# A change to a kernel

A Trainium2 kernel in Tile. Each change is traced through the code before it is run; then its result is given, and at the end why.

## The inputs

From the reference program:

~~~python
D_MODEL = 1024
BATCH = 1
SEQ = 256
DEPTH = 1
N_MEM = 256
ATTN_HEADS = 8
HEAD_DIM = 64
D_ATTN = ATTN_HEADS * HEAD_DIM
D_CONV = D_MODEL - D_ATTN
CONV_WIDTH = 31
Q_BLOCK = 128
MEM_HEADS = 4
MEM_HEAD_DIM = D_MODEL // MEM_HEADS
N_GROUPS = 4
EXPERTS_PER_GROUP = 8
N_EXPERTS = N_GROUPS * EXPERTS_PER_GROUP
TOP_K_IN_GROUP = 2
D_EXPERT = D_MODEL // 2
EPS = 1e-6
OFF_Q = 0
OFF_K = OFF_Q + D_ATTN
OFF_V = OFF_K + D_ATTN
OFF_F = OFF_V + D_ATTN
OFF_C = OFF_F + ATTN_HEADS
D_IN = OFF_C + 2 * D_CONV
HG_HEADS = 8
HG_DK = 128
HG_DV = 128
HG_WIDTH = HG_HEADS * HG_DK
HG_VWIDTH = HG_HEADS * HG_DV
HG_CHUNK = 64
NSA_HEADS = 16
NSA_KV = 4
NSA_GROUP = NSA_HEADS // NSA_KV
NSA_DH = 64
NSA_WIDTH = NSA_HEADS * NSA_DH
NSA_KVW = NSA_KV * NSA_DH
CMP_LEN = 32
CMP_STRIDE = 16
CMP_HIDDEN = 256
SEL_BLOCK = 64
SEL_TOPK = 16
WINDOW = 512
Q_BLOCK_2 = 64
ROPE_THETA = 500000.0
ROPE_DIM = NSA_DH // 4
D_FF = 4 * D_MODEL
PLE_DIM = 256
NEG = -1e30
N_IN = int(sum(IN_SIZES))
def setup_inputs(seed=0):
    out = dict(first_inputs(seed))
    for name, value in second_inputs(seed + 1).items():
        if name != "x":
            out[name + "_2"] = value
    return out
def setup_inputs(seed=0):
    import zlib
    import numpy as np
    out = dict(_drawn_inputs(seed))
    spreads = {}
    factors = {'b_dw': 2.804,
     'conv_ln_b': 3.82,
     'norm_mem_g': 4.055,
     'mem_norm_g': 4.771,
     'b_route_group': 21.56,
     'b_route_expert': 36.922,
     'cmp_pe_k_2': 8.0,
     'b_glu': 2.862,
     'norm_ffn_g': 8.0}
    for name, (base, spread) in spreads.items():
        noise = np.random.default_rng([zlib.crc32(name.encode()), seed]).standard_normal(out[name].shape)
        drawn = base * np.exp(spread * noise) if base else spread * noise
        out[name] = jnp.asarray(drawn.astype(out[name].dtype))
    for name, factor in factors.items():
        out[name] = (out[name] * factor).astype(out[name].dtype)
    return out
~~~

## The kernel

This version passes the check below. Parts that the changes do not touch are left out, as marked.

~~~python
from contextlib import ExitStack
import numpy as np
import concourse.bass as bass
import concourse.tile as tile
from concourse import mybir
F32 = mybir.dt.float32
F32R = mybir.dt.float32r
I32 = mybir.dt.int32
AF = mybir.ActivationFunctionType
OP = mybir.AluOpType
AX = mybir.AxisListType
PSUM = bass.MemoryType.PSUM
S = 256
D = 1024
# ... lines 15 to 17 left out
NE = 32
# ... lines 19 to 22 left out
WARM = (5, 6, 0, 4, 8, (0, 2, 2, 2), 2, 4)
# ... lines 24 to 29 left out
NHV = 2
# ... lines 31 to 33 left out
def _consts():
    p = np.arange(128)
    parts = {}
# ... lines 37 to 40 left out
    parts["iota1"] = np.tile(np.arange(32.0) + 1, (128, 1))
    parts["back8"] = np.tile(np.arange(8.0) - 99, (128, 1))
# ... lines 43 to 59 left out
    return parts, np.concatenate(lv, axis=1).astype(np.float32), e8
# ... lines 61 to 69 left out
def _vec_parts(a):
# ... lines 71 to 74 left out
    return {
# ... lines 76 to 87 left out
        "norm_pre_mix": _cols(a["norm_pre_mix_2"][0]),
# ... lines 89 to 94 left out
def host_arrays(a):
    c, lv, e8 = _consts()
    coff, _ = _layout(c)
    v = _vec_parts(a)
    voff, _ = _layout(v)
    g = lambda n: np.ascontiguousarray(np.asarray(a[n]))
    arr = {
# ... lines 102 to 106 left out
        "w_gate": g("w_gate")[0], "w_up": g("w_up")[0], "w_down": g("w_down")[0],
# ... lines 108 to 113 left out
    for n in ("w_in", "w_branch_a", "w_branch_b", "w_out", "cmp_wk1", "cmp_wk2", "cmp_wv1", "cmp_wv2",
              "w_up", "w_down", "w_ple", "w_ple_gate"):
# ... lines 116 to 120 left out
class B:
    def __init__(self, tc, A, out, coff, voff, taps=None):
        self.tc, self.nc, self.A, self.out = tc, tc.nc, A, out
        self.coff, self.voff, self.taps = coff, voff, taps or {}
        self.ahead = AHEAD
        self.trtag = "tr"
        self.holdq = []
        self.junk = lambda: self.sm.tile([128, 512], F32, name="junk")
# ... lines 129 to 131 left out
    def cst(self, k, rows=128):
        o, n = self.coff[k]
        t, o = (self.cs0, o) if o < 256 else (self.cs, o - 256)
# ... lines 135 to 140 left out
    def wload(self, ap, kc, n, ring=None, pairs=False):
        t = ring.tile([128, 2048], F32, name="w") if ring else self.ring.tile([128, self.RW], F32, name="w")
        v = t[:, :kc * n].rearrange("p (k n) -> p k n", k=kc)
        if pairs:
            for i in range(2):
                r = slice(64 * i, 64 * i + 64)
# ... lines 147 to 151 left out
    def wsplit(self, raw, kc, n):
        hs, ls = [], []
        step = self.RW // 2 // n
        for j in range(0, kc, step):
            g = min(step, kc - j)
            h = self.hl.tile([128, self.RW // 2], F32R, name="wh")
            l = self.hl.tile([128, self.RW // 2], F32R, name="wl")
            hv = h[:, :g * n].rearrange("p (k n) -> p k n", k=g)
            lv = l[:, :g * n].rearrange("p (k n) -> p k n", k=g)
            with ExitStack() as order:
                held = self.holdq.pop(0) if self.holdq else ()
                for i in held:
                    order.enter_context(self.tc.issue_after(i.ins))
                self.nc.scalar.copy(hv, raw[:, j:j + g, :])
                self.nc.vector.tensor_tensor(lv, raw[:, j:j + g, :], hv.bitcast(F32), op=OP.subtract)
            hs += [hv[:, i, :] for i in range(g)]
            ls += [lv[:, i, :] for i in range(g)]
        return hs, ls
    def wchunk(self, ap, kc, n, ring=None, pairs=False):
        with self.tc.high_priority(offset=self.ahead):
            return self.wsplit(self.wload(ap, kc, n, ring, pairs), kc, n)
    def mm(self, out, lhsT, rhs, start, stop):
        return self.nc.tensor.matmul(out, lhsT, rhs, start=start, stop=stop, skip_group_check=True)
    def dense_nat(self, xT, w, K, c0, n, evac, halves=2, ring=None, pairs=False):
        xh, xl = xT
        KC = K // 128
        ps = [self.pmm.tile([128, 512], F32, name="mm") for _ in range(halves)]
        for kg in range(0, KC, 4):
            g = min(4, KC - kg)
            wh, wl = self.wchunk(w[kg * 128:(kg + g) * 128, c0:c0 + n], g, n, ring, pairs)
            for h in range(halves):
                for k in range(g):
                    a = xh(kg + k)[:, h * 128:(h + 1) * 128]
                    b = xl(kg + k)[:, h * 128:(h + 1) * 128]
                    first, last = kg + k == 0, kg + k == KC - 1
                    self.mm(ps[h][:, :n], a, wh[k], first, False)
                    self.mm(ps[h][:, :n], a, wl[k], False, False)
                    self.mm(ps[h][:, :n], b, wh[k], False, last)
        for h in range(halves):
            evac(h, ps[h][:, :n])
    def dense_T(self, xT, w, K, c0, n, starts, evac, cuts=(4, 4)):
        xh, xl = xT
        KC = K // 128
        ps = [self.pmm.tile([128, 2, 256], F32, name="mm") for _ in range((len(starts) + 1) // 2)]
        kg = 0
        for g in cuts:
            wh, wl = self.wchunk(w[kg * 128:(kg + g) * 128, c0:c0 + n], g, n)
            for i, s in enumerate(starts):
                for k in range(g):
                    o = ps[i // 2][:, i % 2, :]
                    first, last = kg + k == 0 and i % 2 == 0, kg + k == KC - 1
                    self.mm(o, wh[k][:, s:s + 128], xh(kg + k), first, False)
                    self.mm(o, wl[k][:, s:s + 128], xh(kg + k), False, False)
                    self.mm(o, wh[k][:, s:s + 128], xl(kg + k), False, last)
            kg += g
        for i in range(len(starts)):
            evac(i, ps[i // 2][:, i % 2, :])
    def sq(self, src, acc, junk=None):
        return self.nc.scalar.activation(self.junk() if junk is None else junk, src, AF.Square, scale=1.0 / 32, accum_out=acc)
    def rfin(self, acc, r, eps=EPS):
        ms = self.sm.tile([128, 1], F32, name="ms", bufs=4)
        self.nc.vector.tensor_scalar(ms, acc[:, 0:1], acc[:, 1:2], eps, op0=OP.add, op1=OP.add)
        return self.nc.gpsimd.tensor_tensor(r, ms, self.mhalf, op=OP.pow)
    def split_out(self, ps, hv, lv, g=None):
        nc = self.nc
        if g is None:
            return nc.scalar.copy(hv, ps), nc.vector.tensor_tensor(lv, ps, hv.bitcast(F32), op=OP.subtract)
        return (nc.scalar.activation(hv, ps, AF.Copy, scale=g),
                nc.vector.scalar_tensor_tensor(lv, ps, g, hv.bitcast(F32), op0=OP.mult, op1=OP.subtract))
    def parts(self, pool, C=8, tag=None):
        t = [[pool.tile([128, 4, S], F32R, name=n + str(i), tag=tag or n + str(i)) for i in range((C + 3) // 4)]
# ... lines 223 to 234 stand in the diff
                    self.nc.tensor.transpose(ps[:, i, hf * 128:(hf + 1) * 128],
                                             x[hf][:, (c + i) * 128:(c + i + 1) * 128], self.cst("ident"))
            with self.urgent():
                for i in range(2):
                    self.evacs.append(self.split_out(ps[:, i, :], h(c + i), l(c + i), g[:, c + i:c + i + 1]))
        return out
    def scaled(self, out, x, r, engines):
        n = x.shape[-1] // 2
        for c, e in enumerate(engines):
            s = slice(c * n, (c + 1) * n)
            if e == "A":
                self.nc.scalar.activation(out[:, s], x[:, s], AF.Copy, scale=r)
            else:
                E = self.nc.vector if e == "V" else self.nc.gpsimd
                E.tensor_scalar(out[:, s], x[:, s], r, None, op0=OP.mult)
    def tr_parts(self, nat, out, g=None, pool=None):
        h, l = out
        for c in range(0, 8, 2):
            ps = pool.tile([128, 2, S], F32, name="mm") if pool else \
                self.ptr.tile([128, 2, S], F32, name="tr", tag=self.trtag)
# ... lines 255 to 260 left out
    def sigmoid(self, out, x, hb=0.0):
        self.nc.scalar.activation(out, x, AF.Tanh, bias=hb, scale=0.5)
        self.nc.gpsimd.tensor_scalar(out, out, 0.5, 0.5, op0=OP.mult, op1=OP.add)
    def silu2(self, out, x, t=None):
        t = out if t is None else t
        self.nc.scalar.activation(t, x, AF.Tanh, scale=0.5)
        self.nc.vector.scalar_tensor_tensor(out, t, 1.0, x, op0=OP.add, op1=OP.mult)
    def exps(self, sc, P, n, nm, sm, r=None):
        nc = self.nc
        H = sc.shape[1]
        nc.vector.tensor_reduce(nm, sc, AX.X, OP.max, negate=True)
        if r is not None:
            nc.vector.tensor_scalar(nm, nm, r, None, op0=OP.mult)
        for i in range(H):
            nc.scalar.activation(P[:, i, :], sc[:, i, :], AF.Exp, bias=nm[:, i:i + 1], scale=1.0 if r is None else r,
                                 accum_out=sm[:, i:i + 1])
    def build(self, upto=99):
        tc, nc, A = self.tc, self.nc, self.A
        with ExitStack() as ctx:
            E = ctx.enter_context
            cp = E(tc.tile_pool(name="cp", bufs=1))
            self.RW = 2080
            self.ring = E(tc.tile_pool(name="ring", bufs=4))
            self.hl = E(tc.tile_pool(name="hl", bufs=3))
            self.X = X = cp.tile([128, 2, D], F32, name="X")
            self.cs0 = cp.tile([128, 256], F32, name="cs0")
            self.cs = cp.tile([128, A["cst"].shape[1] - 256], F32, name="cs")
# ... lines 288 to 290 left out
            with tc.high_priority(offset=100000):
                for h in range(2):
                    nc.sync.dma_start(X[:, h, :], A["x"][h * 128:(h + 1) * 128])
# ... lines 294 to 297 left out
            self.ss = cp.tile([128, 2, 2], F32, name="ss")
# ... lines 299 to 308 left out
            self.s2 = cp.tile([128, 2, 2], F32, name="s2")
            self.r1 = cp.tile([128, 2], F32, name="r1")
            self.moe_plan()
            with tc.tile_pool(name="pmm", bufs=4, space=PSUM) as self.pmm:
# ... lines 313 to 316 left out
        nc, A = self.nc, self.A
        V = nc.vector
# ... lines 319 to 327 left out
        V.tensor_tensor(mx, lb, lm, op=OP.add)
        V.reciprocal(mx, mx)
        V.tensor_tensor(lb, lb, mx, op=OP.mult)
        V.tensor_scalar(lm, lb, -0.5, 0.5, op0=OP.mult, op1=OP.add)
        V.tensor_tensor(lb, lb, lm, op=OP.add)
    def block1(self):
        tc, nc, A = self.tc, self.nc, self.A
        V = nc.vector
        with tc.tile_pool(name="sm1", bufs=1) as self.sm, tc.tile_pool(name="b1", bufs=1) as b1, \
                tc.tile_pool(name="ptr", bufs=2, space=PSUM) as self.ptr, \
                tc.tile_pool(name="pat", bufs=1, space=PSUM) as self.pat:
            X = self.X
            early = tc.tile_pool(name="b1e", bufs=1, side="right")
            be = early.__enter__()
            self.junk = lambda: be.tile([128, 512], F32, name="junk")
            lower, upper = ExitStack(), ExitStack()
            b1y = lower.enter_context(tc.tile_pool(name="b1y", bufs=1))
            bt = upper.enter_context(tc.tile_pool(name="b1t", bufs=1))
            keys = ExitStack()
# ... lines 347 to 350 left out
            with tc.high_priority(offset=100000):
# ... lines 352 to 357 left out
                self.busy(z0[:, :128], z0, WARM[4])
                j1 = be.tile([128, 512], F32, name="junk1")
                for h, c in halves:
                    x, a = X[:, h, c * 512:(c + 1) * 512], self.ss[:, h, c:c + 1]
                    if h:
                        V.tensor_tensor_reduce(j1, x, x, 1.0 / 1024, 0.0, OP.mult, OP.add, a)
                    else:
                        self.sq(x, a)
                for h in range(2):
                    self.rfin(self.ss[:, h, :], self.rx[:, h:h + 1])
            rX = [self.rx[:, h:h + 1] for h in range(2)]
            xn = bk.tile([128, 2, D], F32, name="mX")
            with self.urgent():
                for h in range(2):
                    self.scaled(xn[:, h, :], X[:, h, :], rX[h], ENG[0])
            xT = self.norm_T([xn[:, 0, :], xn[:, 1, :]], "norm_mix_g", self.parts(b1x))
            self.holdq = [[], self.evacs[1], self.evacs[3], self.evacs[5]]
            sg = be.tile([128, 4, S], F32, name="sg", tag="t4a")
# ... lines 376 to 470 left out
                        sc = self.ptr.tile([128, 2, kb], F32, name="tr")
# ... lines 472 to 481 left out
                        pt = self.ptr.tile([128, 384], F32, name="tr")
# ... lines 483 to 509 left out
            mu = self.pmm.tile([128, S], F32, name="mm")
# ... lines 511 to 517 left out
            va = self.pmm.tile([128, 2], F32, name="mm")
# ... lines 519 to 525 left out
            vr = self.pmm.tile([128, S], F32, name="mm")
# ... lines 527 to 594 left out
                        pt = self.ptr.tile([128, 2, S], F32, name="tr")
# ... lines 596 to 613 left out
            def keep(c):
                def f(h, ps):
                    x = X[:, h, c * 512:(c + 1) * 512]
                    self.y[h][c] = ps
                    with self.urgent():
                        V.tensor_tensor(x, x, ps, op=OP.add)
                        self.sq(x, self.ss[:, h, c:c + 1], ps)
                        if c:
                            self.rfin(self.ss[:, h, :], self.rx[:, h:h + 1])
                    nc.scalar.copy(ps, x)
                return f
            for c in range(2):
                self.dense_nat(oT, A["w_mo"], D, c * 512, 512, keep(c), ring=ring2)
                xv = self.logits(c, b1, pl)
            with tc.high_priority(offset=self.ahead):
                for i in range(len(self.slots)):
                    with tc.issue_after(asked.ins) if i >= BEFORE else ExitStack():
# ... lines 631 to 633 left out
            with tc.high_priority(offset=self.ahead):
                for _ in range(NRD):
                    self.mload()
            with tc.tile_pool(name="rt", bufs=1) as rt:
                self.route(rt, pl, xv[:, 0, :])
    def first_max(self, name, *vals):
        V = self.nc.vector
        st = []
        for i, (v, o, m) in enumerate(vals):
# ... lines 643 to 645 left out
            for _ in sh[:-1]:
                back = back[:, None]
            st.append((v, m, o, self.rtile(f"t{name}{i}", sh), self.rtile(f"i{name}{i}", sh[:-1] + [1]), back.to_broadcast(b), b))
        for v, m, o, t, x, back, b in st:
            V.tensor_reduce(m, v, AX.X, OP.max)
# ... lines 651 to 654 left out
        for v, m, o, t, x, back, b in st:
            V.tensor_reduce(x, t, AX.X, OP.min)
        for v, m, o, t, x, back, b in st:
            V.tensor_tensor(o, back, x.to_broadcast(b), op=OP.is_equal)
    def busy(self, t, x, n, pool=None):
        a = t if len(t.shape) == 2 else t.rearrange("p a b -> p (a b)" if len(t.shape) == 3 else "p a b c -> p (a b c)")
        m = a.shape[1]
        ps = pool.tile([128, 256], F32, name="sp") if pool else self.ptr.tile([128, 256], F32, name="tr")
        for _ in range(n):
            self.nc.tensor.matmul(ps[:m, :x.shape[1]], a, x, start=True, stop=True)
    def logits(self, c, pool, pl):
        nc = self.nc
        for h in range(2):
            with self.urgent():
                xv = pool.tile([128, 4, 128], F32, name="lx", bufs=2)
                ps = self.ptr.tile([128, 4, 128], F32, name="tr")
                for i in range(4):
                    j = c * 4 + i
                    nc.tensor.transpose(ps[:, i, :], self.X[:, h, j * 128:(j + 1) * 128], self.cst("ident"))
# ... lines 674 to 677 left out
    def route(self, pool, pl, x):
        tc, nc = self.tc, self.nc
        V = nc.vector
        sel, gates, gover, pos = self.sel, self.gates, self.gover, self.pos
        T = self.rtile = lambda name, sh: pool.tile([128] + sh, F32, name=name)
        with self.urgent():
            lg = T("lg", [2, 36])
            gl, el = lg[:, :, 0:4], lg[:, :, 4:36].rearrange("p h (g e) -> p h g e", g=4)
            b4 = [128, 2, 4, 8]
            oh1, oh2, goh = T("oh1", [2, 4, 8]), T("oh2", [2, 4, 8]), T("goh", [2, 4])
            m1, m2, gm = T("m1", [2, 4, 1]), T("m2", [2, 4, 1]), T("gm", [2, 1])
            pr = self.ptr.tile([128, 2, 32], F32, name="tr")
            for h in range(2):
                V.scalar_tensor_tensor(lg[:, h, :], pl[h], self.rx[:, h:h + 1], self.br, op0=OP.mult, op1=OP.add)
                if h:
                    self.busy(x, x, WARM[7])
                    self.busy(lg, x, WARM[0])
                self.first_max(h, (el[:, h], oh1[:, h], m1[:, h]), (gl[:, h], goh[:, h], gm[:, h]))
                if h:
                    self.busy(oh1, x, WARM[1])
                e2 = T(f"e2{h}", [4, 8])
                V.scalar_tensor_tensor(e2, oh1[:, h], -3e38, el[:, h], op0=OP.mult, op1=OP.add)
                self.first_max(h, (e2, oh2[:, h], m2[:, h]))
                if h:
                    self.busy(oh2, x, WARM[2])
# ... lines 703 to 708 left out
            self.busy(sel, x, WARM[3])
            V.scalar_tensor_tensor(pos, pr, 1.0, sel, op0=OP.add, op1=OP.mult)
            last = self.onehots(0, self.oh)
            with tc.issue_after(last.ins):
                V.tensor_scalar(sel, pos, float(CAP) + 0.5, None, op0=OP.is_gt)
                ge, gs, p2, den = T("ge", [2, 4]), T("gs", [2, 1]), T("p2", [2, 4, 1]), T("den", [2, 4, 1])
# ... lines 715 to 718 left out
                nc.scalar.activation(T("tb", [2, 4]), ge, AF.Silu)
                V.tensor_reduce(gs, ge, AX.X, OP.add)
# ... lines 721 to 731 left out
    def beyond(self, pool):
        nc = self.nc
        V = nc.vector
        with self.urgent():
            pc = pool.tile([1, 64], F32, name="sp")
            self.mm(pc, self.cst("ones")[:, 0:1], self.sel.rearrange("p h e -> p (h e)"), True, True)
            nf = self.sm.tile([1, 1], F32, name="nof")
            V.tensor_reduce(nf, pc, AX.X, OP.add)
            V.tensor_copy(self.nov, nf)
    def onehots(self, q, P):
        bs = [128, 2, 4, CAP]
        with self.urgent():
            return self.nc.vector.tensor_tensor(
                P.rearrange("p h (e j) -> p h e j", e=4), self.cst("iota1")[:, None, None, :].to_broadcast(bs),
                self.pos[:, :, 4 * q:4 * q + 4, None].to_broadcast(bs), op=OP.is_equal)
    def moe_plan(self):
        A = self.A
        self.plan = []
        runs = lambda w, r: w.rearrange("(p r) n -> p r n", r=r)
        for q in range(NE // 4):
            e = slice(4 * q, 4 * q + 4)
            for w in (A["w_gate"], A["w_up"]):
                self.plan += [runs(w[i, j * 512:(j + 1) * 512, :], 4) for j in range(2) for i in range(4 * q, 4 * q + 4)]
            if q < NE // 4 - 1:
                self.plan += [runs(A["w_down"][i, j * 256:(j + 1) * 256, :], 2)
# ... lines 757 to 764 stand in the diff
        pool = self.pools[-1].__enter__()
        self.slots += [pool] * n
        return pool
    def mload(self):
        pool = self.slots[self.nplan % len(self.slots)]
        if self.plan[self.nplan] is None:
            t = pool.tile([128, 2048], F32, name="w")[:, :D]
            self.nc.sync.dma_start(t, self.bcast(self.A["final_g"], D))
            self.raws.append(t)
            self.nplan += 1
            return
        if pool is self.hl:
            t = [pool.tile([128, self.RW // 2], F32, name=n)[:, :1024] for n in ("wh", "wl")]
        else:
            t = [pool.tile([128, self.RW if pool is self.ring else 2048], F32, name="w")[:, :2048]]
        src = self.plan[self.nplan]
        n = src.shape[1] // len(t)
        t = [a.rearrange("p (r n) -> p r n", r=n) for a in t]
# ... lines 783 to 788 stand in the diff
            with self.tc.high_priority(offset=self.ahead):
                self.mload()
        return self.raws.pop(0)
    def moe(self):
        tc, nc, A = self.tc, self.nc, self.A
        V = nc.vector
        X, y, gates = self.X, self.y, self.gates
        NQ = NE // 4
        with tc.tile_pool(name="smm", bufs=1) as self.sm, tc.tile_pool(name="mo", bufs=1, reuse_waits="tile") as mo:
            T = lambda n, name: mo.tile([128, n], F32, name=name)
            with tc.tile_pool(name="pbig", bufs=2, space=PSUM) as pbig, \
                    tc.tile_pool(name="psm", bufs=2, space=PSUM) as psm:
                oh, xs, rsl, pt, od = self.oh, {}, {}, {}, {}
                def gather(q, n=4):
                    xs[q] = T(1024, "xs").rearrange("p (k s) -> p k s", k=8)
                    for c0 in range(0, 8, n):
                        g = psm.tile([128, n, 128], F32, name="sp")
                        for c in range(n):
                            for h in range(2):
                                j, r = divmod(c0 + c, 4)
                                x = X[:, h, j * 512:(j + 1) * 512].rearrange("t (p r) -> t r p", r=4)[:, r, :]
                                self.mm(g[:, c, :], x, oh[:, h, :], h == 0, h == 1)
                        gain = self.vec("ffn_runs")[:, c0:c0 + n, None].to_broadcast([128, n, 128])
                        with self.urgent():
                            V.tensor_tensor(xs[q][:, c0:c0 + n, :], g, gain, op=OP.mult)
                        yield
                    ps = psm.tile([128, 1], F32, name="sp")
# ... lines 816 to 818 left out
                    with self.urgent():
                        V.tensor_copy(rsl[q], ps)
                    yield
                def products(a, ps):
                    for k in range(8):
                        if k % 4 == 0:
                            w = [self.mtake() for _ in range(4)]
                        for e in range(4):
                            s = slice(32 * e, 32 * e + 32)
                            self.mm(ps[s], a(k)[:, s], w[e][k % 4], k == 0, k == 7)
                        yield
                def down(a, ps):
                    for k in range(4):
                        if k % 2 == 0:
                            w = [self.mtake() for _ in range(4)]
                        for c in range(2):
                            for e in range(4):
                                s = slice(32 * e, 32 * e + 32)
                                self.mm(ps[c][s], a(k)[:, s], w[e][k % 2][:, c * 512:(c + 1) * 512], k == 0, k == 3)
                        yield
                def down_last(a, ps):
                    for k in range(4):
                        w = self.mtake()
                        for e in range(4):
                            s = slice(32 * e, 32 * e + 32)
                            self.mm(ps[s], a(k)[:, s], w[e], k == 0, k == 3)
                        yield w[3]
                def gates_t(q):
                    pd = T(S, "pd").rearrange("p (h s) -> p h s", h=2)
                    ps = psm.tile([128, S], F32, name="sp")
                    with self.urgent():
# ... lines 850 to 854 left out
                    pt[q] = T(S, "pt")
                    with self.urgent():
                        nc.scalar.copy(pt[q], ps)
                def combine(q, c):
                    for h in range(2):
                        self.mm(y[h][c], pt[q][:, h * 128:(h + 1) * 128], od[q, c], False, q == NQ - 1)
                def over():
                    self.overflow(y, T, psm)
                first = gather(0, 2)
                next(first), next(first)
                for q in range(NQ):
                    ps = pbig.tile([128, 512], F32, name="bg")
                    for k, _ in enumerate(products(lambda k: xs[q][:, k, :], ps)):
                        if not q:
                            next(first, None)
                        if k == OV and not q:
                            self.beyond(psm)
                            over()
                        if 0 < k < 3 and q:
                            combine(q - 1, k - 1)
                        if k == 4:
                            gates_t(q)
                    sg = T(512, "sg")
                    with self.urgent():
                        nc.scalar.activation(sg, ps, AF.Silu, scale=rsl[q])
                    if q + 1 < NQ:
                        self.onehots(q + 1, oh)
                    ps = pbig.tile([128, 512], F32, name="bg")
                    for _ in products(lambda k: xs[q][:, k, :], ps):
                        pass
                    tp = psm.tile([128, 4, 128], F32, name="sp")
                    ht = T(512, "ht").rearrange("p (f s) -> p f s", f=4)
                    with self.urgent():
                        V.scalar_tensor_tensor(sg, ps, rsl[q], sg, op0=OP.mult, op1=OP.mult)
                    for f in range(4):
                        g = sg[:, f * 128:(f + 1) * 128]
                        if q < NQ - 1:
                            j, r = divmod(f, 2)
                            g = sg[:, j * 256:(j + 1) * 256].rearrange("s (p r) -> s r p", r=2)[:, r, :]
                        nc.tensor.transpose(tp[:, f, :], g, self.cst("ident"))
                    with self.urgent():
                        nc.scalar.copy(ht, tp)
                    if q < NQ - 1:
                        ps = [pbig.tile([128, 512], F32, name="bg") for _ in range(2)]
                        for k, _ in enumerate(down(lambda k: ht[:, k, :], ps)):
                            if k == 1:
                                for _ in gather(q + 1):
                                    pass
                        with self.urgent():
                            od[q, 0] = T(512, "od")
                            nc.scalar.copy(od[q, 0], ps[0])
                            od[q, 1] = T(512, "ht")
# ... lines 907 to 938 stand in the diff
                p.__exit__(None, None, None)
            with self.urgent():
                for h in range(2):
                    q = [self.sm.tile([128, 1], F32, name=f"q{i}") for i in range(3)]
                    V.tensor_scalar(q[0], self.ss[:, h, 0:1], self.ss[:, h, 1:2], EPS, op0=OP.add, op1=OP.add)
                    V.tensor_scalar(q[1], q[0], EPS, s2[:, h, 0:1], op0=OP.mult, op1=OP.add)
                    V.tensor_scalar(q[2], q[1], s2[:, h, 1:2], None, op0=OP.add)
                    nc.gpsimd.tensor_tensor(self.rx[:, h:h + 1], q[2], self.mhalf, op=OP.pow)
                    nc.gpsimd.tensor_tensor(self.r1[:, h:h + 1], q[0], self.mhalf, op=OP.pow)
    def urgent(self):
        return self.tc.high_priority(offset=self.ahead + 300)
    def overflow(self, y, T, psm):
        tc, nc, A = self.tc, self.nc, self.A
        V = nc.vector
        n = nc.values_load(self.nov[0:1, 0:1], min_val=0, max_val=512, skip_runtime_bounds_check_because="a count")
        def load(ap):
            nc.gpsimd.dma_start(raw, ap)
            return raw
        with tc.If(n > 0):
            xT = [t[:, i * 128:(i + 1) * 128] for t in (T(512, "od"), T(512, "sg")) for i in range(4)]
            hd = [t[:, i * 128:(i + 1) * 128] for t in (T(S, "pt"), T(S, "pd")) for i in range(2)]
            raw, t, ge = T(512, "ht"), T(128, "ov"), T(1, "ge")
            for h in range(2):
                V.tensor_scalar(t, self.cst("ident"), self.rx[:, h:h + 1], None, op0=OP.mult)
                for k in range(8):
                    ps = psm.tile([128, 128], F32, name="sp")
                    self.mm(ps, self.X[:, h, k * 128:(k + 1) * 128], t, True, True)
                    V.tensor_scalar(xT[k], ps, self.vec("norm_ffn_g")[:, k:k + 1], None, op0=OP.mult)
                with tc.For_i(0, NE, 1) as e:
                    for w in (A["w_gate"], A["w_up"]):
                        we = w[bass.ds(e, 1)].rearrange("o k n -> (o k) n")
                        ps = psm.tile([128, 4, 128], F32, name="sp")
                        for k in range(8):
                            raw = load(we[k * 128:(k + 1) * 128, :])
                            for f in range(4):
                                self.mm(ps[:, f, :], raw[:, f * 128:(f + 1) * 128], xT[k], k + f == 0, k == 7)
# ... lines 975 to 979 left out
                    we = A["w_down"][bass.ds(e, 1)].rearrange("o k n -> (o k) n")
                    V.tensor_copy(ge, self.gover[:, h, bass.ds(e, 1)])
                    for c in range(2):
                        ps = psm.tile([128, 512], F32, name="sp")
                        for k in range(4):
                            raw = load(we[k * 128:(k + 1) * 128, c * 512:(c + 1) * 512])
                            self.mm(ps, hd[k], raw, k == 0, k == 3)
                        for j in range(0, 512, 128):
                            nc.scalar.activation(t, ps[:, j:j + 128], AF.Copy, scale=ge)
                            self.mm(y[h][c][:, j:j + 128], self.cst("ident"), t, False, False)
    def rope(self, x, hf, H):
        G = self.nc.gpsimd
# ... lines 992 to 1001 left out
    def post(self, m, ps, h, c, gb, acc):
        with self.urgent():
            self.posted = self.sq(ps, acc[:, h, c:c + 1])
            self.nc.vector.tensor_tensor(m, ps, gb[:, c * 512:(c + 1) * 512], op=OP.mult)
    def post_add(self, m, h, acc, eps=EPS):
        r = self.sm.tile([128, 1], F32, name="rp", bufs=2)
        with self.urgent():
            self.rfin(acc[:, h, :], r, eps)
            for c in range(2):
                x = self.X[:, h, c * 512:(c + 1) * 512]
                last = self.nc.vector.scalar_tensor_tensor(x, m[:, c * 512:(c + 1) * 512], r, x, op0=OP.mult, op1=OP.add)
        return last
    def block2(self):
        tc = self.tc
        with tc.tile_pool(name="eo", bufs=1) as eo:
            on = eo.tile([128, 2, D], F32, name="on")
            self.mixer(on)
            self.ffn([on[:, h, :] for h in range(2)])
    def mixer(self, on):
        tc, nc, A = self.tc, self.nc, self.A
        V = nc.vector
        X = self.X
        W = A["w_in_2"]
        with tc.tile_pool(name="sm2", bufs=1) as self.sm, tc.tile_pool(name="b2", bufs=1) as b2, \
                tc.tile_pool(name="s4", bufs=NS4) as s4p, \
                tc.tile_pool(name="pmm", bufs=NPM, space=PSUM) as self.pmm:
            s4 = lambda name, sh=None, dt=F32: s4p.tile(sh or [128, D], dt, name=name, tag="s4")
            first = ExitStack()
            self.pat = first.enter_context(tc.tile_pool(name="pat", bufs=1, space=PSUM))
# ... lines 1031 to 1040 stand in the diff
            uT = self.norm_T(un, "norm_pre_mix", self.parts(s4p, tag="s4"))
            for h in range(2):
                V.tensor_scalar(X[:, h, :], X[:, h, :], self.r1[:, h:h + 1], None, op0=OP.mult)
            self.tap("x3", X)
            ya = [on[:, h, :] for h in range(2)]
            with tc.tile_pool(name="hg", bufs=2) as hg:
                att = self.hgrn(uT, W, on, hv, hg, php, self.nsa(uT, W, s4, b2))
            self.tap("on", ya[0])
            first.close()
            with tc.tile_pool(name="s5", bufs=2) as s5p, tc.tile_pool(name="ap", bufs=1) as ap, \
                    tc.tile_pool(name="ptr", bufs=NPT, space=PSUM) as self.ptr, \
                    tc.tile_pool(name="pat", bufs=NPA, space=PSUM) as self.pat, \
                    tc.tile_pool(name="pax", bufs=NHP, space=PSUM) as pax:
                s5 = lambda name: s5p.tile([128, D], F32, name=name, tag="s5")
                with tc.high_priority(offset=ATT):
                    yb = self.parts(s4p, tag="s4")
                    att(ap, pax, yb)
                def ev_g(c):
                    def f(h, ps):
                        t = self.sm.tile([128, 512], F32, name="sgt", bufs=2)
                        self.silu2(t, ps)
# ... lines 1062 to 1064 left out
                for c in range(2):
                    self.dense_nat(uT, W, D, 3072 + c * 512, 512, ev_g(c))
                sg = {}
                def gate(n, c0, new):
                    sg[n] = [new("sg" + n) for _ in range(2)]
                    for c in range(2):
                        self.dense_nat(uT, W, D, c0 + c * 512, 512,
                                       lambda h, ps: nc.scalar.activation(sg[n][h][:, c * 512:(c + 1) * 512], ps,
                                                                          AF.Tanh, scale=0.5))
                gate("a", 6704, s5)
                gate("b", 7728, s4)
                yT = self.tr_parts(ya, self.parts(s4p, tag="s4"), self.vec("gnorm"), self.pmm)
                for c in range(2):
                    s = slice(c * 512, (c + 1) * 512)
                    self.dense_nat(yT, A["w_branch_a_2"], D, c * 512, 512,
                                   lambda h, ps: V.scalar_tensor_tensor(sg["a"][h][:, s], sg["a"][h][:, s], 1.0, ps,
                                                                     op0=OP.add, op1=OP.mult))
                def ev_m(c):
                    s = slice(c * 512, (c + 1) * 512)
                    def f(h, ps):
                        V.scalar_tensor_tensor(sg["b"][h][:, s], sg["b"][h][:, s], 1.0, ps, op0=OP.add, op1=OP.mult)
                        V.tensor_tensor(sg["a"][h][:, s], sg["a"][h][:, s], sg["b"][h][:, s], op=OP.add)
                    return f
                for c in range(2):
                    self.dense_nat(yb, A["w_branch_b_2"], D, c * 512, 512, ev_m(c), pairs=True)
                gb = s4("gbm")
                nc.scalar.dma_start(gb, self.bcast(A["norm_post_mix_2"], D))
                mT = self.tr_parts(sg["a"], self.parts(s4p, tag="s4"), 0.5)
                m = [s4("m") for _ in range(2)]
                for c in range(2):
                    s = slice(c * 512, (c + 1) * 512)
                    self.dense_nat(mT, A["w_out_2"], D, c * 512, 512,
                                   lambda h, ps: self.post(m[h][:, s], ps, h, c, gb, self.s2))
                for h in range(2):
                    self.added = self.post_add(m[h], h, self.s2)
                self.tap("h1", X)
                pn = s4("pn", [128, 2, 256])
                nc.scalar.dma_start(pn, A["p_2"].rearrange("(h p) d -> p h d", p=128))
                pt = [s4(n, [128, 2, S], F32R) for n in ("pTh", "pTl")]
                pT = tuple(lambda k, t=t: t[:, k, :] for t in pt)
                ps = self.ptr.tile([128, 2, S], F32, name="tr", tag=self.trtag)
# ... lines 1106 to 1110 left out
                for c in range(2):
                    s = slice(c * 512, (c + 1) * 512)
                    self.dense_nat(pT, A["w_ple_2"], 256, c * 512, 512, lambda h, ps: nc.scalar.activation(ya[h][:, s], ps, AF.Copy, scale=0.5))
    def values(self, uT, hv, c, r=None):
        def ev(h, ps):
            self.nc.scalar.activation(hv[h][:, c * 512:(c + 1) * 512], ps, AF.Copy, scale=r[h] if r else 1.0)
        self.dense_nat(uT, self.A["w_in_2"], D, 2048 + c * 512, 512, ev)
    def hgrn(self, uT, W, on, hv, hg, php, other):
        tc, nc = self.tc, self.nc
        V = nc.vector
        t = lambda n, sh=(128, 2, S): hg.tile(list(sh), F32, name=n)
        for b in range(4):
            fo, qq = t("fo"), t("qq")
            def ev_f(i, ps):
                nc.scalar.activation(fo[:, i, :], ps, AF.Tanh, scale=0.5)
                V.tensor_scalar(fo[:, i, :], fo[:, i, :], self.lm[:, 2 * b + i:2 * b + i + 1],
                                self.lb[:, 2 * b + i:2 * b + i + 1], op0=OP.mult, op1=OP.add)
            self.dense_T(uT, W, D, 1024 + b * 256, 256, [0, 128], ev_f, cuts=(8,))
            self.dense_T(uT, W, D, b * 256, 256, [0, 128],
                         lambda i, ps: self.silu2(qq[:, i, :], ps), cuts=(8,))
            if b % 2 == 0 and b // 2 >= NHV:
                self.values(uT, hv, b // 2)
            self.heads(fo, qq, hv, on, 2 * b, t, php)
# ... lines 1134 to 1137 left out
    def heads(self, fo, qq, hv, on, h0, tile, php):
        nc = self.nc
        hp = f"hp{h0 // 2 % 2}"
        V = nc.vector
        kk, qf, T, At = tile("kk"), tile("qf"), tile("T", (128, 512)), tile("At", (128, 4, 128))
        A2 = self.sm.tile([128, 2, 128], F32, name="A2", bufs=2)
        V.tensor_scalar(kk, fo, -1.0, 1.0, op0=OP.mult, op1=OP.add)
        V.tensor_tensor(qf, qq, fo, op=OP.mult)
        nc.gpsimd.memset(At, 0.0)
        def pairs(q, L):
# ... lines 1148 to 1152 left out
            for j in range(4):
                i, w = divmod(j, 2)
                t = slice(w * 128, (w + 1) * 128)
# ... lines 1156 to 1163 left out
        while m < 128:
            if m < 64:
                pairs(qf, 2 * m)
            else:
# ... lines 1168 to 1172 left out
                nc.scalar.copy(At[0:64, :, 64:128], ps[0:64])
# ... lines 1174 to 1176 left out
            part = lambda a: tv[:, :, a:a + 1].to_broadcast([128, n, m])
# ... lines 1178 to 1183 left out
        ps = php.tile([128, 2, 128], F32, name=hp)
# ... lines 1185 to 1195 left out
        sq = self.sm.tile([128, 2, 2, 128], F32, name="sgt", bufs=2)
        nc.scalar.activation(sq, po, AF.Square, scale=sc)
        ss = self.sm.tile([128, 2, 2], F32, name="hss", bufs=2)
# ... lines 1199 to 1205 left out
    def nsa(self, uT, W, s4, b2):
        tc, nc, A = self.tc, self.nc, self.A
        V = nc.vector
# ... lines 1209 to 1222 left out
        def compress():
# ... lines 1224 to 1252 left out
            ht = self.sm.tile([128, 2, 128], F32, name="cht")
# ... lines 1254 to 1272 left out
                ps = self.ptr.tile([128, 2, S], F32, name="tr", tag=self.trtag)
# ... lines 1274 to 1284 left out
        for c, ps in turned(qn):
# ... lines 1286 to 1289 left out
        ps = self.pat.tile([128, 2, 48], F32, name="po")
# ... lines 1291 to 1315 left out
            pt = self.ptr.tile([128, 2, 128], F32, name="tr")
# ... lines 1317 to 1332 left out
                ps = self.ptr.tile([128, S], F32, name="tr")
# ... lines 1334 to 1346 left out
        for c, ps in turned(qn):
# ... lines 1348 to 1352 left out
        def att(ap, pax, out):
# ... lines 1354 to 1365 left out
                sc = self.ptr.tile([128, 2, kb], F32, name="tr")
# ... lines 1367 to 1388 left out
            def values(hf, G):
                PT = [PTs.pop((hf, G, br)) for br in range(2)]
                po = self.pat.tile([128, 4, 128], F32, name="po")
                rows = [slice(64 * gi, 64 * gi + 64) for gi in range(2)]
                with tc.issue_after(self.turned.ins):
                    for br in range(2):
                        for m in range(hf + 1):
                            for gi in range(2):
                                g = 2 * G + gi
                                self.mm(po[rows[gi]], vv[br][:, m, g * 64:(g + 1) * 64], PT[br][:, m, gi], br + m == 0,
                                        br == 1 and m == hf)
                        for a in range(0 if br else 2):
                            for gi in range(2):
                                self.mm(po[rows[gi], a::2, :], VB[:, a, 2 * G + gi, :], cPT[hf], False, False)
                t = slice(hf * 128, (hf + 1) * 128)
                self.split_out(po, yh(4 * G, 4)[:, :, t], yl(4 * G, 4)[:, :, t])
# ... lines 1405 to 1413 left out
    def ffn(self, e):
        tc, nc, A = self.tc, self.nc, self.A
        V = nc.vector
        X = self.X
        with tc.tile_pool(name="smf", bufs=1) as self.sm, tc.tile_pool(name="ff", bufs=1) as ff, \
                tc.tile_pool(name="hlF", bufs=8) as hlF:
            m = [ff.tile([128, D], F32, name=f"fm{h}") for h in range(2)]
            gb = ff.tile([128, D], F32, name="gbf")
            nc.scalar.dma_start(gb, self.bcast(A["norm_post_mlp_2"], D))
            with tc.tile_pool(name="py2", bufs=1, space=PSUM) as py, \
                    tc.tile_pool(name="pmm", bufs=4, space=PSUM) as self.pmm:
                self.ptr, self.trtag = self.pmm, "mm"
                vT = self.norm_T([X[:, 0, :], X[:, 1, :]], "norm_pre_mlp", self.parts(ff))
                ev = self.evacs[-1]
# ... lines 1428 to 1438 left out
                def up(n):
                    fh = ff.tile([128, 4, S], F32R, name="fh", bufs=2)
                    fl = ff.tile([128, 4, S], F32R, name="fl", bufs=2)
                    def ev(i, ps):
                        t = ff.tile([128, S], F32, name="ft", bufs=4)
                        with self.urgent():
                            nc.scalar.activation(t, ps, AF.Relu)
                            V.tensor_tensor(t, t, t, op=OP.mult)
                            self.squared = (nc.scalar.copy(fh[:, i, :], t), V.tensor_tensor(
                                fl[:, i, :], t, fh[:, i, :].bitcast(F32), op=OP.subtract))
# ... lines 1449 to 1451 left out
                for n in range(N):
# ... lines 1453 to 1459 left out
                    for h, c in [(i // 2, i % 2) if end else (i % 2, i // 2) for i in range(4)]:
                        if c not in ws:
                            ws[c] = self.wchunk(A["w_down_2"][n * 512:(n + 1) * 512, c * 512:(c + 1) * 512], 4, 512)
                        wh, wl = ws[c]
# ... lines 1464 to 1468 left out
                        if end:
                            self.post(m[h][:, c * 512:(c + 1) * 512], y[h][c], h, c, gb, self.s2)
                            if c:
                                last = self.post_add(m[h], h, self.s2, self.rx[:, h:h + 1])
            with tc.tile_pool(name="pmm", bufs=4, space=PSUM) as self.pmm, \
                    tc.tile_pool(name="ptr", bufs=2, space=PSUM) as self.ptr:
# ... lines 1475 to 1479 left out
                W = A["w_ple_gate_2"]
                ws = {}
                for h in range(2):
                    t = slice(h * 128, (h + 1) * 128)
                    for k in range(0, 8, 4):
                        ps = self.ptr.tile([128, 4, 128], F32, name="tr")
                        for i in range(4):
                            nc.tensor.transpose(ps[:, i, :], X[:, h, (k + i) * 128:(k + i + 1) * 128], self.cst("ident"))
                        with self.urgent():
                            ev = self.split_out(ps, hT[0](k, 4)[:, :, t], hT[1](k, 4)[:, :, t])
                    acc = self.sm.tile([128, 4], F32, name="eacc", bufs=2)
                    for n, (c, w) in enumerate(PIECES[h]):
# ... lines 1492 to 1494 left out
                        ps = self.pmm.tile([128, 512], F32, name="mm")[:, :w]
                        c0 = c % 512
# ... lines 1497 to 1517 left out
def kernel(**inputs):
# ... lines 1519 to 1522 left out
    A = {k: nc.dram_tensor(k + "_in", v.shape, mybir.dt.from_np(v.dtype), kind="ExternalInput").ap()
# ... lines 1524 to 1529 left out
~~~

## The check

Each version is built for the chip and then run in the instruction-level simulator with its race detector on. The run must end, and the outputs must be finite and agree with the reference within bounds. A version can fail by a data race, a semaphore race, a deadlock, NaN or inf, wrong values, a read of memory that it has not written, or a refusal by the build. The simulator fills memory that was never written with NaN and refuses most reads of bytes that still belong to an earlier tile. Tile gives a tile its slot at its first write; tiles of one tag take their slots in the order in which the code first writes them, while other ready work may be reordered; a deadlock over slots is found when the kernel is built.

## Change 1, to the kernel above

~~~diff
--- before.py
+++ after.py
@@ -223,12 +223,12 @@
              for n in ("xTh", "xTl")]
         return tuple((lambda k, j=1, t=t[i]: t[k // 4][:, k % 4:k % 4 + j, :] if j > 1 else t[k // 4][:, k % 4, :])
                      for i in range(2))
-    def norm_T(self, x, gk, out, n=D):
+    def norm_T(self, x, gk, out, n=D, c0=0):
         C = n // 128
         h, l = out
         g = self.vec(gk)
         self.evacs = []
-        for c in range(0, C, 2):
+        for c in range(c0, C, 2):
             ps = self.ptr.tile([128, 2, S], F32, name="tr", tag=self.trtag)
             for hf in range(2):
                 for i in range(2):
@@ -757,8 +757,12 @@
                               for j in range(2) for i in range(4 * q, 4 * q + 4)]
                 continue
             self.plan.append(None)
-            self.plan += [A["w_down"][e, k * 128:(k + 1) * 128, c * 512:(c + 1) * 512].rearrange("e p n -> p e n")
-                          for c in range(2) for k in range(4)]
+            for c in range(2):
+                self.plan += [A["w_down"][e, k * 128:(k + 1) * 128, c * 512:(c + 1) * 512].rearrange("e p n -> p e n")
+                              for k in range(4)]
+                if not c:
+                    self.plan += [A["w_in_2"][0:512, n:n + 512].rearrange("(k p) n -> p k n", p=128)
+                                  for n in (2048, 2560)]
         self.nplan, self.raws = 0, []
     def more(self, n):
         self.pools.append(self.tc.tile_pool(name=f"r{len(self.pools)}", bufs=n, side="right", reuse_waits="tile"))
@@ -783,6 +787,8 @@
         for j, a in enumerate(t):
             self.nc.sync.dma_start(a, src[:, j * n:(j + 1) * n])
         self.raws.append([a[:, i, :] for a in t for i in range(n)])
+        if len(self.plan) - 7 < self.nplan < len(self.plan) - 3:
+            self.raws[-1] = [a[:, i:i + 2, :] for a in t for i in range(0, n, 2)]
         self.nplan += 1
     def mtake(self):
         if not self.raws:
@@ -907,32 +913,48 @@
                             V.tensor_copy(od[q, 1], ps[1])
                         continue
                     gb = self.mtake()
+                    s2 = self.s2
+                    self.junk = lambda: T(512, "sg")
                     for c in range(2):
+                        if c:
+                            wv = [self.mtake() for _ in range(2)]
                         ps = pbig.tile([128, 512], F32, name="bg")
-                        for k, w in enumerate(down_last(lambda k: ht[:, k, :], ps)):
-                            if c and k == 1:
-                                combine(q, 0)
-                            if c and WARM[5][k]:
-                                self.busy(w[:, :128], w[:, :256], WARM[5][k], psm)
+                        for _ in down_last(lambda k: ht[:, k, :], ps):
+                            pass
                         od[q, c] = T(512, "od")
+                        cs = slice(c * 512, (c + 1) * 512)
                         with self.urgent():
                             nc.scalar.copy(od[q, c], ps)
-                combine(NQ - 1, 1)
-                self.busy(od[q, 1][:, :128], self.cs[:, :256], WARM[6], psm)
-                s2 = self.s2
-                self.junk = lambda: T(512, "sg")
-                with self.urgent():
+                            combine(q, c)
+                            for h in range(2):
+                                last = V.tensor_tensor(X[:, h, cs], y[h][c], gb[:, cs], op=OP.mult)
+                        with self.urgent() if not c else ExitStack():
+                            for h in range(2):
+                                self.sq(y[h][c], self.ss[:, h, c:c + 1])
+                        if not c:
+                            uT = self.ring.tile([128, self.RW], F32R, name="w")
+                            uT = [uT[:, i * 1024:(i + 1) * 1024].rearrange("p (k t) -> p k t", k=4) for i in range(2)]
+                            self.ptr, self.trtag = psm, "sp"
+                            self.norm_T([X[:, h, :] for h in range(2)], "norm_pre_mix",
+                                        [lambda k, t=t: t[:, k, :] for t in uT], 512)
+                            self.trtag = "tr"
+                        for h in range(2):
+                            self.sq(X[:, h, cs], s2[:, h, c:c + 1])
+                    part = self.part = self.ring.tile([128, self.RW], F32, name="w")[:, :2048].rearrange(
+                        "p (h n) -> p h n", h=2)
                     for c in range(2):
-                        s = slice(c * 512, (c + 1) * 512)
+                        ps = [(psm.tile([128, 512], F32, name="sp") if c else self.pmm.tile([128, 512], F32, name="mm"))
+                              for _ in range(2)]
+                        for g, raw in enumerate(wv[c]):
+                            wh, wl = self.wsplit(raw, 2, 512)
+                            for h in range(2):
+                                for k in range(2):
+                                    a, b = (t[:, 2 * g + k, h * 128:(h + 1) * 128] for t in uT)
+                                    self.mm(ps[h], a, wh[k], g + k == 0, False)
+                                    self.mm(ps[h], a, wl[k], False, False)
+                                    self.mm(ps[h], b, wh[k], False, g + k == 2)
                         for h in range(2):
-                            last = V.tensor_tensor(X[:, h, s], y[h][c], gb[:, s], op=OP.mult)
-                for c in range(2):
-                    s = slice(c * 512, (c + 1) * 512)
-                    with self.urgent() if not c else ExitStack():
-                        for h in range(2):
-                            self.sq(y[h][c], self.ss[:, h, c:c + 1])
-                        for h in range(2):
-                            self.sq(X[:, h, s], s2[:, h, c:c + 1])
+                            nc.scalar.copy(part[:, h, c * 512:(c + 1) * 512], ps[h])
             self.junk = lambda: self.sm.tile([128, 512], F32, name="junk")
             self.holdq = [[]] + [[last]] * 2
             for p in reversed(self.pools):
@@ -1031,10 +1053,17 @@
             self.ptr = first.enter_context(tc.tile_pool(name="ptr", bufs=2, space=PSUM))
             php = first.enter_context(tc.tile_pool(name="php", bufs=1, space=PSUM))
             rX = [self.rx[:, h:h + 1] for h in range(2)]
-            uT = self.norm_T([X[:, 0, :], X[:, 1, :]], "norm_pre_mix", self.parts(s4p, tag="s4"))
+            lo = [s4(n, [128, 4, S], F32R) for n in ("uTh", "uTl")]
+            self.norm_T([X[:, 0, :], X[:, 1, :]], "norm_pre_mix", [lambda k, t=t: t[:, k - 4, :] for t in lo], c0=4)
+            uT = tuple(lambda k, t=t: t[:, k, :] for t in lo)
             hv = [s4("hv") for _ in range(2)]
-            for c in range(NHV):
-                self.values(uT, hv, c, rX)
+            for h in range(2):
+                nc.scalar.activation(self.part[:, h, :], self.part[:, h, :], AF.Copy, scale=rX[h])
+            for c in range(2):
+                def ev(h, ps):
+                    cs = slice(c * 512, (c + 1) * 512)
+                    V.scalar_tensor_tensor(hv[h][:, cs], ps, rX[h], self.part[:, h, cs], op0=OP.mult, op1=OP.add)
+                self.dense_nat(uT, W[512:1024], 512, 2048 + c * 512, 512, ev)
             un = [s4("un") for _ in range(2)]
             for h in range(2):
                 self.scaled(un[h], X[:, h, :], rX[h], ENG[3])
~~~

### Trace

1. The hunks in order.
   - `norm_T` gains `c0=0` and loops over `range(c0, C, 2)`.
   - `moe_plan` inserts two `w_in_2` pieces between the two `w_down` halves of the last quarter.
   - `mload` rewrites the last entry of `raws` as pair slices over a window of `nplan` values.
   - The tail of `moe` takes `wv`, runs the norm and mixing sums per half, transposes half of X through `psm`, and accumulates a partial product into `self.part`. It uses ring tag "w", PSUM tags "sp" and "mm", and F32R tiles. The two `busy` calls go.
   - `mixer` builds only chunks 4 to 7, then adds `part` to the second half of the product in `hv`.

2. `norm_T` with `c0=4`, `n=D`: C = 8, so c = 4 and 6. The output lambda is `t[:, k - 4, :]`, giving indices 0 to 3 of a [128, 4, 256] tile. The call in `moe` passes 512 as `n`, so C = 4 and c = 0 and 2, with columns 0 to 511 of X. Index use is inside the shapes both times. `self.evacs` gets two passes of two entries.

3. Plan shapes. `A["w_in_2"][0:512, n:n + 512].rearrange("(k p) n -> p k n", p=128)` is [128, 4, 512]. In `mload`, a ring slot gives one view of 2048 columns and `n = src.shape[1] // len(t)` = 4, hence [128, 4, 512]. An `hl` slot gives two views of 1024 and n = 2, hence two of [128, 2, 512]. The DMA shapes match in both cases. The name `w_in_2` is the one that `mixer` reads as `W`.

4. Plan positions. Let L be `len(self.plan)`. For the last quarter the code appends `None`, then with c = 0 four `w_down` pieces, then the two `w_in_2` pieces, then with c = 1 four `w_down` pieces. Nothing follows in `moe_plan`; the next line is `self.nplan, self.raws = 0, []`. Counting from the end:
   - L-1, L-2, L-3, L-4: `w_down`, c = 1, k = 3, 2, 1, 0.
   - L-5, L-6: `w_in_2` at 2560 and 2048.
   - L-7 to L-10: `w_down`, c = 0.
   - L-11: `None`.

5. Question: does the window pick exactly L-6 and L-5? The line is `if len(self.plan) - 7 < self.nplan < len(self.plan) - 3:`. It stands before `self.nplan += 1`, and `src = self.plan[self.nplan]` used the same value, so `nplan` is the index of the piece being loaded. The integers strictly between L-7 and L-3 are L-6, L-5 and L-4. Three pieces match, and the third is `w_down` for c = 1, k = 0. The `None` branch increments and returns on its own, so it does not shift the count.

6. What the third piece becomes. For an ordinary piece of shape [128, 4, 512] the entry is `[a[:, i, :] for a in t for i in range(n)]`, four views of [128, 512]. At L-4 it is replaced by `[a[:, i:i + 2, :] for a in t for i in range(0, n, 2)]`. With a ring slot, i = 0 and 2 give two views; with `hl`, one view from each of two tiles gives two as well. Either way the list has two views of [128, 2, 512].

7. Who takes it. `mtake` returns `self.raws.pop(0)`, first in, first out, and the pieces are loaded in plan order. The consumption in the last quarter is `gb = self.mtake()` (L-11), then four in `down_last` for c = 0 (L-10 to L-7), then `wv = [self.mtake() for _ in range(2)]` (L-6, L-5), then `down_last` for c = 1. Its first trip, k = 0, takes L-4.

8. The use. `down_last` runs `self.mm(ps[s], a(k)[:, s], w[e], k == 0, k == 3)` for e = 0 to 3. At e = 0 the output is [32, 512] while `w[0]` has 1024 columns per partition. The Trainium skill's PSUM page limits one matmul's output to a single bank of 512 fp32. Even were that call accepted, e = 2 asks for `w[2]` from a list of two entries, a Python index error while the kernel is being traced. This does not depend on the schedule, and no instruction has run by then.

9. Could prefetching change it? Early `mload` calls in `block1` and elsewhere only advance `nplan` sooner; the test is on the index, not the time. A slot from any pool yields two entries, by step 6. It remains a fault for every pool.

10. The remaining places, briefly. For `wv`, each entry holds two raw views, and `wsplit(raw, 2, 512)` has step 2080 // 2 // 512 = 2, so one pass yields two high and two low slices. Sums run with g + k == 0 starting and g + k == 2 stopping; the pairs (g, k) give 0, 1, 1, 2, so only the first starts and the last stops. These shapes fit.

11. PSUM tags. `y` holds the `pmm` tiles, four of them with `bufs=4`. The new "mm" tiles for c = 0 need slots of the oldest tiles; `y[h][0]` has its last reads in the c = 0 products and squares, which precede them in the code. With `pbig` 2 and `psm` 2, the banks sum to 8. No cycle shows there.

12. `part` is written by `nc.scalar.copy` for both c and h before `mixer` scales it in place. It sits in a ring slot, and two `wchunk` loads for the `hv` product fit the other ring slots while it is held. `rX` is computed from `self.ss`, `q` and `s2` at the end of `moe`, as its reads require. The scaling by `rX` of both partial products is consistent. Space sums cannot be formed, because the pool sizes are partly left out.

13. Forecast. The certain fault is the window in `mload`, one index too wide: the first `w_down` piece of the second half is handed out as two paired views, and `down_last` needs four single ones. Tracing the kernel should stop there with a shape refusal or an index error, before any race or value can matter.

Verdict before the run: the build refuses it (chance of passing: 3 in 100).

### Result

The version was refused by the build.

~~~text
AssertionError: matmul output free dimension mismatch: expected 1024 (rhs free dimension), but got 512
  line 314, in build: self.moe()
  line 922, in moe: for _ in down_last(lambda k: ht[:, k, :], ps):
  line 850, in down_last: self.mm(ps[s], a(k)[:, s], w[e], k == 0, k == 3)
  line 174, in mm: return self.nc.tensor.matmul(out, lhsT, rhs, start=start, stop=stop, skip_group_check=True)
~~~

## Trying a fix

Step 5 found it, with 6 to 8: index L-4 gets paired views, so `w[0]` in `down_last` carries the message's 1024 rhs columns against 512 in `ps[s]`. The repair must bound the window in `mload` to L-6 and L-5, leaving `wv` its pairs.

~~~diff
--- before.py
+++ after.py
@@ -788,5 +788,5 @@
             self.nc.sync.dma_start(a, src[:, j * n:(j + 1) * n])
         self.raws.append([a[:, i, :] for a in t for i in range(n)])
-        if len(self.plan) - 7 < self.nplan < len(self.plan) - 3:
+        if len(self.plan) - 7 < self.nplan < len(self.plan) - 4:
             self.raws[-1] = [a[:, i:i + 2, :] for a in t for i in range(0, n, 2)]
         self.nplan += 1
~~~

The window now holds only L-6 and L-5, the two `w_in_2` pieces; L-4 again gives `down_last` four views of 512 columns. No tile or count is added. The first fault stopped the build early, so a later one may show: `uT` and `part` occupy ring slots, and `wsplit` takes `hl` slots that may also hold raw pieces. The slot counts partly rest on left-out lines, but no certain cycle appears. Chance of passing: 66 in 100.

The patched version passed the check.

The run confirms that with the bound at `- 4` the whole change builds and passes, though the patched version was not run on a chip. The patch cures the fault for the check, adds no order and gives up no part of the change. No other printed place needs the same mend. The forecast's worry over `ring` and `hl` slots rested partly on left-out lines; no hunk was tested alone.

## Why change 1 failed

A view set by plan position belongs to whichever consumer pops that entry. The window in `mload` must therefore admit exactly the entries that `wv` takes, since `raws` is popped at its head in plan order. Outside the DoubleRow modes, a matmul's output must have the free size of its rhs, which `down_last` meets only with single views. Before the change every weight entry was a list of single views, with no rewrite of `raws[-1]`.

On a chip. The build refuses this version, so no program exists and nothing reaches a chip.

The trace in hindsight. Steps 4 to 8 decided it, and they hold on the point: the positions counted from the plan's end, the three integers in the window, and the take order.

Step 8 also quotes the one-bank limit, which was not the rule applied; the message compares the rhs with the output. The index error at e = 2 was never reached.

Step 12's claim that the loads fit the other ring slots rested partly on left-out lines, and the patched run met no refusal there. The patched version differs only in the bound and passed, so the accumulation flags, the "mm" and "sp" slots and `part` raised no objection in the check as parts of the whole.

To carry over. When pieces are inserted into a load plan and an index window gives them a different view, number the entries from the end and list every integer the strict bounds admit. Then follow the queue to the consumer of each one and compare its expected shape.
